# A change to a kernel

A Trainium2 kernel in raw Bass. Each change is traced through the code before it is run; then its result is given, and at the end why.

## The inputs

From the reference program:

~~~python
D_MODEL = 1024
BATCH = 1
SEQ = 256
DEPTH = 2
CHUNK = 64
EPS = 1e-6
HEAD_DIM = 64
ATTN_WIDTH = D_MODEL // 2
ATTN_HEADS = ATTN_WIDTH // HEAD_DIM
ROPE_DIM = HEAD_DIM // 4
ROPE_THETA = 500000.0
IDX_HEADS = 4
IDX_DIM = 64
IDX_SCALE = (IDX_DIM ** -0.5) * (IDX_HEADS ** -0.5)
TOPK_MAX = 256
QBLOCK = 64
CONV_WIDTH = D_MODEL // 2
CONV_GROUPS = 8
CONV_K = 3
N_BRANCH = 2
MLP_HIDDEN = 4 * D_MODEL
PROJ_SIZES = (ATTN_WIDTH, ATTN_WIDTH, ATTN_WIDTH, IDX_HEADS * IDX_DIM, IDX_DIM, IDX_HEADS,
              CONV_WIDTH, CONV_WIDTH, CONV_WIDTH, N_BRANCH * D_MODEL)
IN_COLS = sum(PROJ_SIZES)
DEPTH_2 = 1
N_HEADS_A = 8
N_KV_A = 2
GROUP_A = N_HEADS_A // N_KV_A
N_HEADS_B = 8
WINDOW = 128
WIN_BLOCK = 128
T5_BUCKETS = 32
T5_MAX_DIST = 128
GRID_W = 64
NA_ROWS = 8
NA_COLS = 16
PEER_HEADS = 8
PEER_KEYS = 128
N_EXPERTS = PEER_KEYS * PEER_KEYS
PEER_QDIM = 256
PEER_HALF = PEER_QDIM // 2
PEER_TOPK = 16
PEER_CHUNK = 128
NEG = -1e30
W_QA = N_HEADS_A * HEAD_DIM
def setup_inputs(seed=0):
    out = dict(first_inputs(seed))
    for name, value in second_inputs(seed + 1).items():
        if name != "x":
            out[name + "_2"] = value
    return out
def setup_inputs(seed=0):
    import zlib
    import numpy as np
    out = dict(_drawn_inputs(seed))
    spreads = {}
    factors = {'norm1_g_2': 4.387,
     'sink_a_2': 64.0,
     'out_norm_a_2': 58.667,
     'out_norm_b_2': 51.328,
     'final_g_2': 23.235,
     'norm2_g_2': 13.419}
    for name, (base, spread) in spreads.items():
        noise = np.random.default_rng([zlib.crc32(name.encode()), seed]).standard_normal(out[name].shape)
        drawn = base * np.exp(spread * noise) if base else spread * noise
        out[name] = __import__('jax').numpy.asarray(drawn.astype(out[name].dtype))
    for name, factor in factors.items():
        out[name] = (out[name] * factor).astype(out[name].dtype)
    return out
~~~

## The kernel

This version passes the check below. Parts that the changes do not touch are left out, as marked.

~~~python
import math
import numpy as np
from contextlib import ExitStack
import concourse.bass as bass
from concourse import mybir
F32 = mybir.dt.float32
F32R = mybir.dt.float32r
U32 = mybir.dt.uint32
ALU = mybir.AluOpType
ACT = mybir.ActivationFunctionType
AX = mybir.AxisListType
ENG = mybir.EngineType
P = 128
T, D = 256, 1024
NT, KD = T // P, D // P
# ... lines 16 to 23 left out
HID = 4 * D
# ... lines 25 to 53 left out
class Line:
    def __init__(self, eng, sem):
        self.eng, self.sem, self.n, self.seen = eng, sem, 0, {}
    def wait(self, *marks):
        for mark in marks:
            if mark is None:
                continue
            sem, value = mark
            if isinstance(value, int):
                if self.seen.get(sem.name, 0) >= value:
                    continue
                self.seen[sem.name] = value
            self.eng.wait_ge(sem, value)
    def done(self, instruction):
        instruction.then_inc(self.sem, 1)
        self.n += 1
        return self.sem, self.n
    def go(self, marks, method, *args, **kw):
        self.wait(*marks)
        return self.done(method(*args, **kw))
    def restart(self):
        self.n, self.seen = 0, {}
def build(nc, stream, x_in, gains2, gain_cols, conv_w, w_ada, b_ada, c_cols, kept_in, rope_in, na_mask_in,
          t5_in, t5_hot, rpb_pad, sinks, sub_keys, gain_out, out):
    ctx = ExitStack()
    with ctx:
        def sb(c, name, shape, dt=F32):
            return c.enter_context(nc.sbuf_tensor(name, shape, dt))
        def sem(name):
            return ctx.enter_context(nc.semaphore(name))
        t5_dram = nc.dram_tensor("t5_by_distance", [1, H * T5_W], F32, kind="Internal").ap()
        t5_rows = nc.dram_tensor("t5_rows", [P, H * T5_W], F32, kind="Internal").ap()
        rpb_rows = nc.dram_tensor("rpb_rows", [GRID_W, H * NA_DR * P], F32, kind="Internal").ap()
        x_dram = nc.dram_tensor("x_parked", [NT, P, D], F32, kind="Internal").ap()
        ada_dram = nc.dram_tensor("ada_rows", [ADA_GROUPS, D], F32, kind="Internal").ap()
        raw = sb(ctx, "raw", [P, RING, PIECE])
        w_hi = sb(ctx, "w_hi", [P, RING, PIECE], F32R)
        w_lo = sb(ctx, "w_lo", [P, RING, PIECE], F32R)
        sb(ctx, "gap_before_u", [P, U_SHIFT])
        u_hi = sb(ctx, "u_hi", [P, KD, T], F32R)
        u_lo = sb(ctx, "u_lo", [P, KD, T], F32R)
        sb(ctx, "gap_behind_u", [P, U_REST])
        a_hi = sb(ctx, "a_hi", [P, 2, T], F32R)
        a_lo = sb(ctx, "a_lo", [P, 2, T], F32R)
        kept = sb(ctx, "kept", [P, 2 * P + PT + 2 * LAYERS * KD])
        ident, iota, iota16 = kept[:, 0:P], kept[:, P:2 * P], kept[:, 2 * P:2 * P + PT]
        gains = kept[:, 2 * P + PT:].rearrange("p (g k) -> p g k", g=2 * LAYERS)
        first_gain = gains[:, 0, :]
        st = sb(ctx, "st", [P, 10, NT])
        rm = sb(ctx, "rm", [P, 4, NT])
        c_col, c_tmp = sb(ctx, "c_col", [P, KD]), sb(ctx, "c_tmp", [P, 2, KD])
        one, one_r = sb(ctx, "one", [P, 1]), sb(ctx, "one_r", [P, 1], F32R)
        c_col = c_col[:, :]
        bank = [ctx.enter_context(nc.psum_tensor(f"bank{i}", [P, 512], F32)) for i in range(8)]
        landed = [sem(f"landed{i}") for i in range(RING)]
        s_hi = sem("s_hi")
        s_split = sem("s_split")
        s_used = sem("s_used")
        s_relu = sem("s_relu")
        s_act = sem("s_act")
        s_kept, s_cw, s_rope, s_c = (sem(n) for n in (
            "s_kept", "s_cw", "s_rope", "s_c"))
        s_t5, s_t5w, s_t5b, s_na, s_gain2, s_sink, s_naw, s_sk = (sem(n) for n in (
            "s_t5", "s_t5w", "s_t5b", "s_na", "s_gain2", "s_sink", "s_naw", "s_sk"))
        s_wada = [sem(f"s_wada{i}") for i in range(ADA_RING)]
        s_biased = sem("s_ada_biased")
        s_ada = sem("s_ada")
        s_ahi, s_alo = sem("s_ada_hi"), sem("s_ada_lo")
        s_asum = sem("s_ada_sum")
        s_row = sem("s_ada_row")
        s_stored = sem("s_ada_stored")
        s_free = sem("s_ada_row_free")
        s_ada1, s_ada2 = sem("s_ada_norm1"), sem("s_ada_rest")
        s_x = [sem(f"s_x{i}") for i in range(2 * NT)]
        s_t5r = sem("s_t5r")
        s_t5c = sem("s_t5c")
        s_park, s_back, s_out = sem("s_park"), sem("s_back"), sem("s_out")
        s_z = sem("s_z")
        s_chain = sem("s_chain")
        s_eq = sem("s_eq")
        s_hs = sem("s_hs")
        s_g = sem("s_g")
        s_m = sem("s_m")
        s_kept_g = sem("s_kept_g")
        s_mu = sem("s_mu")
        s_ah = sem("s_ah")
        s_al = sem("s_al")
# ... lines 141 to 147 stand in the diff
        bank_marks = [[None, None], [None, None]]
        def dyn(k):
            return at["quads"] * k
        def split_hi(c):
            s = c % RING
            nc.scalar.wait_ge(landed[s], dyn(16) + 16 * (c // RING + 1))
            if c >= RING:
                nc.scalar.wait_ge(s_used, dyn(RING) + (c - RING + 1))
            nc.scalar.activation(w_hi[:, s, :], raw[:, s, :], ACT.Copy).then_inc(s_hi, 1)
        def split_lo(c):
            s = c % RING
            nc.vector.wait_ge(s_hi, dyn(RING) + (c + 1))
            nc.vector.tensor_tensor(w_lo[:, s, :], raw[:, s, :], w_hi[:, s, :].bitcast(F32),
                                    ALU.subtract).then_inc(s_split, 1)
        def split(c):
            split_hi(c)
            split_lo(c)
        def next_piece(last=False):
            c = at["piece"]
            at["piece"] = c + 1
            if not last:
                split(c + AHEAD)
            nc.tensor.wait_ge(s_split, dyn(RING) + (c + 1))
            return c % RING
        def used(instruction):
            instruction.then_inc(s_used, 1)
# ... lines 174 to 199 left out
        def piece_a(o, lhs, ks, width, first, final, banks=()):
            s = next_piece()
            for j, k in enumerate(ks):
                for tt in range(NT):
# ... lines 204 to 206 left out
                    for n in range(width // 512):
                        col = j * width + n * 512
# ... lines 209 to 211 left out
                        if last and width == D:
                            bank_marks[tt][n] = PE.done(i) if tt + n < NT else None
            m = used(i)
            if final and width == D:
# ... lines 216 to 220 left out
        norm_late, junk_mark, got_sums = [], [None], [None]
# ... lines 222 to 226 left out
                M.matmul(bank[b][:, :], one_r[:, 0:1].to_broadcast([P, P]), one_r[:, 0:1].to_broadcast([P, 512]),
                         start=True, stop=True, skip_group_check=True)
        def transposes(b, sources, marks):
            take(b)
            PE.wait(*marks)
            for j, src in enumerate(sources):
                i = M.transpose(bank[b][:, j * P:(j + 1) * P], src, ident)
            return PE.done(i)
        def split_bank(src, hi, lo, mark, extra=()):
            m = AC.go((mark, *extra), S.activation, hi, src, ACT.Copy)
            return VE.go((m, mark), V.tensor_tensor, lo, src, hi.bitcast(F32), ALU.subtract), m
        def root(ss, n, m, width=1):
            v, minus_half, y, t = (ss[:, j, 0:n] for j in (1, 2, 3, 4))
            guess = ROOT_GUESS + 0.5 * math.log2(width) * 2 ** 23
            m1 = VE.go((m,), V.tensor_scalar, y.bitcast(U32), v.bitcast(U32), -0.5, guess, ALU.mult, ALU.add)
            m = VE.go((m,), V.tensor_scalar, minus_half, v, -0.5 / width, None, ALU.mult)
            VE.wait(m1)
            marks = [m] * n
            for _ in range(3):
                for i in range(n):
                    c = slice(i, i + 1)
                    marks[i] = VE.go((marks[i],), V.scalar_tensor_tensor, t[:, c], y[:, c], minus_half[:, c], y[:, c],
                                     ALU.mult, ALU.mult)
                for i in range(n):
                    c = slice(i, i + 1)
# ... lines 252 to 257 stand in the diff
                m = AC.go((marks[tt][n], junk_mark[0]), S.activation, junk, src[:, tt, cols], ACT.Square,
# ... lines 259 to 267 stand in the diff
            if scale is None:
                m = VE.go((bank_marks[tt][n],), V.tensor_tensor, cols, cols, bank[b][:, :], ALU.add)
            else:
                m = VE.go((bank_marks[tt][n], scale[1]), V.scalar_tensor_tensor, cols, bank[b][:, :],
                          scale[0][:, tt:tt + 1], cols, ALU.mult, ALU.add)
            free[b] = (m,)
            return m
        def held_pieces(count, lhs, acc, steps, whole=False, ahead=True):
            c = at["piece"]
            next_piece(not ahead)
            at["piece"] += count - 1
            for tt in range(NT):
                for n in range(2):
                    cols = slice(n * 512, (n + 1) * 512)
                    for j in range(count):
                        if tt == n == 0 and j:
                            nc.tensor.wait_ge(s_split, dyn(RING) + (c + j + 1))
                        s = (c + j) % RING
                        i = mm3(acc[tt][n], *lhs(j, tt), w_hi[:, s, cols], w_lo[:, s, cols],
                                whole and j == 0, j == count - 1)
                        if tt + n == NT:
                            i.then_inc(s_used, 1)
                    bank_marks[tt][n] = PE.done(i) if tt + n < NT else (s_used, dyn(RING) + (c + count))
                    next(steps, None)
            return list(range(c + AHEAD + 1, c + AHEAD + count))
        def added_and_turned(count, lhs, acc, x, gain, first_bank, scale=None):
            marks, turned, ready = [[None, None], [None, None]], {}, []
            turn_bank = (first_bank, 9 - first_bank, 6, 7, 0, 1, 2, 3)
            def turn(k, tt):
                if tt == 0:
                    take(turn_bank[k])
                PE.wait(marks[tt][k // 4], (s_kept, 16))
                i = M.transpose(bank[turn_bank[k]][:, tt * P:(tt + 1) * P], x[:, tt, k * P:(k + 1) * P], ident)
                if tt == NT - 1:
                    turned[k] = PE.done(i)
            def lower(k):
                src = bank[turn_bank[k]][:, 0:T]
                m1 = AC.go((turned[k],), S.activation, u_hi[:, k, :], src, ACT.Copy, scale=gain[:, k:k + 1])
# ... lines 306 to 309 left out
            def steps():
                marks[0][0] = add_chunk(x, 0, 0, scale)
                yield
                marks[0][1] = add_chunk(x, 0, 1, scale)
                squares(x, space_junk, 5, marks, 0)
                yield
                marks[1][0] = add_chunk(x, 1, 0, scale)
# ... lines 317 to 319 left out
                marks[1][1] = add_chunk(x, 1, 1, scale)
# ... lines 321 to 336 left out
            return ready, marks
# ... lines 338 to 343 left out
        def attention(tt, nk, q, k, v, bias, bias_mark, buf, o, marks, pairs, sink=None):
            p, pt = buf["p"], buf["pt"]
            mx, nm, sm, ri, es = (buf["rows"][:, j, :] for j in range(5))
            for hp in range(H // 2):
                sbank = buf["score_banks"][hp]
                take(sbank)
                PE.wait(*marks)
# ... lines 351 to 353 left out
                m = PE.done(i)
# ... lines 355 to 369 left out
            if sink is not None:
                e_m = AC.go((m,), S.activation, es, es, ACT.Exp)
            for h in range(H):
                m1 = AC.go((m,), S.activation, p[:, h, 0:nk], p[:, h, 0:nk], ACT.Exp,
# ... lines 374 to 383 left out
            for kt in range(nk // P):
                for g in range(2):
# ... lines 386 to 392 left out
                    else:
                        e1 = AC.go((t, buf.get("pt_free")), S.activation, dst, src, ACT.Copy)
# ... lines 395 to 407 left out
            t = PE.done(i)
# ... lines 409 to 414 left out
            buf["done"] = m
# ... lines 416 to 421 left out
        ph1 = ctx.enter_context(ExitStack())
        x = sb(ph1, "x", [P, NT, D])
        xn = sb(ph1, "xn", [P, NT, D])
        space = sb(ph1, "space", [P, 4, D])
# ... lines 426 to 431 left out
        gains_b = sb(ph1, "gains_b", [P, 2, D])
        gate1 = sb(ph1, "gate1", [P, D])
        gcol = sb(ph1, "gcol", [P, 2, KD])
        acol = sb(ph1, "acol", [P, 4, KD])
        st2, sst = sb(ph1, "st2", [P, 6, NT]), sb(ph1, "sst", [P, 2, 6, NT])
# ... lines 437 to 483 left out
        G.wait_ge(s_x[1], 16)
        G.dma_start(hot, t5_hot).then_inc(s_t5, 16)
        G.dma_start(t5, t5_in).then_inc(s_t5, 16)
        G.dma_start(c_col, c_cols).then_inc(s_c, 16)
        G.dma_start(rope_t[:, :, :].rearrange("p a n -> p (a n)"), rope_in).then_inc(s_rope, 16)
        G.dma_start(cw_all[:, :, :], conv_w).then_inc(s_cw, 16)
        nc.vector.memset(prod[:, :, 0:TAPS - 1], 0.0)
        G.wait_ge(s_t5c, 1)
        G.dma_start(t5_dram.rearrange("a (h n) -> (a h) n", h=H), t5_row).then_inc(s_t5w, 16)
        def after_piece(n):
            G.wait_ge(s_used, n)
        G.wait_ge(s_t5w, 16)
        for j in range(8):
            after_piece(20 + 2 * j)
            n = GRID_W // 8
            G.dma_start(rpb_rows[j * n:(j + 1) * n], rpb_pad.partition_broadcast(n).rearrange(
                "p a n -> p (a n)")).then_inc(s_naw, 16)
        for j in range(8):
            after_piece(20 + 2 * (8 + j))
            n = P // 8
            G.dma_start(t5_rows[j * n:(j + 1) * n], t5_dram.partition_broadcast(n).rearrange(
                "p a n -> p (a n)")).then_inc(s_t5r, 16)
        def after_tile(n):
            G.wait_ge(s_relu, n)
        def load_ada(layer, n):
            k = layer * ADA_PER_LAYER * KD + n
            if k >= ADA_RING:
                G.wait_ge(s_ada, k - ADA_RING + 1)
            G.dma_start(ada_raw[:, n % ADA_RING, :], w_ada[k]).then_inc(s_wada[n % ADA_RING], 16)
        def start_ada(layer):
            after_tile(layer * KH + 1)
        def store_ada(g):
            G.wait_ge(s_row, g + 1)
            G.dma_start(ada_dram[g:g + 1, :], ada_row).then_inc(s_stored, 16)
            G.wait_ge(s_stored, 16 * (g + 1))
            G.dma_start(ada_dram[g:g + 1, :], b_ada[g:g + 1, :], accum_op=ALU.add).then_inc(s_biased, 16)
            G.sem_inc(s_free, 1)
        G.sem_inc(s_free, 1)
        start_ada(0)
        for g in range(ADA_PER_LAYER):
            for k in range(KD):
                load_ada(0, g * KD + k)
            if g:
                store_ada(g - 1)
        store_ada(ADA_PER_LAYER - 1)
        x_marks = [[(s_x[tt], 16)] * 2 for tt in range(NT)]
        space_junk = work[:, :, :].rearrange("p a n -> p (a n)")
        ones = VE.go((), V.memset, one[:, :], 1.0)
        ones = VE.go((ones,), V.tensor_copy, one_r[:, :], one[:, :])
        PE.wait(ones)
        keep_clock(4, 20)
        split_hi(0)
        split_lo(0)
        u_ready = []
        for k, b in enumerate((5, 0, 1, 2, 3, 6, 7, 4)):
            i = transposes(b, [x[:, tt, k * P:(k + 1) * P] for tt in range(NT)], (*x_marks[0], *x_marks[1], (s_kept, 16)))
            m1 = AC.go((i, (s_kept, 16)), S.activation, u_hi[:, k, :], bank[b][:, 0:T], ACT.Copy,
                       scale=first_gain[:, k:k + 1])
            m = VE.go((m1, i, (s_kept, 16)), V.scalar_tensor_tensor, u_lo[:, k, :], bank[b][:, 0:T],
                      first_gain[:, k:k + 1], u_hi[:, k, :].bitcast(F32), ALU.mult, ALU.subtract)
            free[b] = (m1, m)
            u_ready.append((m1, m))
        for c in range(1, AHEAD):
            split(c)
        for tt in range(NT):
            got_sums[0] = squares(x, space_junk, 5, x_marks, tt)
        for layer in range(LAYERS):
            U = (u_hi, u_lo)
            got = {}
            def main_part():
                plan = [("iq", iqT, 0, 2), ("ik", ikT, 0, 1), ("k", kT, 0, 2), ("k", kT, 2, 2),
                        ("q", qT, 0, 2), ("q", qT, 2, 2)]
                for n, (name, dst, f, parts) in enumerate(plan):
                    b = 5 - n % 2
                    take(b)
# ... lines 559 to 562 left out
                    if name == "ik":
                        m = AC.go((m,), S.activation, ikT[0:DH + 32, :], bank[b][0:DH + 32, 0:T], ACT.Copy)
                    else:
                        m = AC.go((m,), S.activation, dst[:, f:f + 2, :].rearrange("p a n -> p (a n)"), bank[b][:, :],
# ... lines 567 to 576 left out
                for tt in range(NT):
                    mv = AC.go((m, got["rm"]), S.activation, v_sb[:, tt, :], bank[tt][:, :], ACT.Copy,
# ... lines 579 to 582 left out
                for f in (0, 2):
                    for name in ("cC", "ch"):
# ... lines 585 to 589 left out
                        if name == "cC":
                            mc = AC.go((m, got.get("prod")), S.activation, cc[:, 0, :], bank[b][:, :], ACT.Copy)
# ... lines 592 to 622 left out
                def sigmoid_part(f, m):
                    got["gate"] = AC.go((m,), S.activation, gate[:, f:f + 2, :], gate[:, f:f + 2, :], ACT.Tanh,
                                        scale=0.5)
                for f in range(0, 2 * KD, 2):
# ... lines 627 to 639 left out
                    if layer == 0 and f == 0:
                        mc = AC.go(((s_c, 16),), S.activation, c_tmp[:, 0, :], c_col, ACT.Tanh, scale=0.5)
# ... lines 642 to 667 left out
            def side_part():
                m = token_roots(got_sums[0])
                VE.go((m,), V.tensor_copy, rm[:, 0, :], st[:, 3, :])
                VE.go((m,), V.scalar_tensor_tensor, rm[:, 1, :], st[:, 3, :], DH ** -0.5 * IH ** -0.5, st[:, 3, :],
                      ALU.mult, ALU.mult)
                got["rm"] = VE.go((m,), V.tensor_scalar, rm[:, 2, :], st[:, 3, :], DH ** -0.5, None, ALU.mult)
# ... lines 674 to 685 left out
                t = PE.done(i)
                m = AC.go((t, got_sums[0]), S.activation, R, bank[6][:, 0:T], ACT.Copy)
# ... lines 688 to 698 left out
                t = got["iw"] = PE.done(i)
                for tt in range(NT):
                    iw_m = AC.go((t, got["rm"]), S.activation, iw[:, tt, :], bank[6][:, tt * 32:tt * 32 + IH],
# ... lines 702 to 708 left out
                for tt in range(NT):
# ... lines 710 to 721 left out
                    t = PE.done(i)
                    sc = score[:, tt, 0:nk]
                    for j in range(2):
                        m = AC.go((t, got["rot", 0], got["rot", 1]), S.activation, rot[:, j, 0:2 * nk],
# ... lines 726 to 765 left out
                for tt in range(NT):
# ... lines 767 to 776 left out
                    t = transposes(7, [o_sb[:, tt, k * P:(k + 1) * P] for k in range(KW)],
                                   (buf["done"],))
# ... lines 779 to 788 left out
            def split_merged(g):
                src = cc[:, g % 2, :].rearrange("p (a n) -> p a n", a=2)
                hi, lo = u_hi[:, 2 * g:2 * g + 2, :], u_lo[:, 2 * g:2 * g + 2, :]
                m1 = AC.go((merged[g], u_read), S.activation, hi, src, ACT.Copy, scale=0.5)
# ... lines 793 to 819 left out
            for k in range(KD - held):
                PE.wait(*u_marks[k // 2])
                piece_a(acc, U, (k,), D, k == 0, False)
# ... lines 823 to 895 left out
            got_sums[0] = squares(x, space_junk, 5, x_sums, 1)
            m = token_roots(got_sums[0])
            m = VE.go((m,), V.tensor_tensor, rm[:, 3, :], st[:, 3, :], st[:, 3, :], ALU.mult)
# ... lines 899 to 937 left out
            if layer < LAYERS - 1:
                u_ready, x_sums = added_and_turned(*last_downs, x, gains[:, layer + 1, :], 5, mlp_scale)
                got_sums[0] = squares(x, space_junk, 5, x_sums, 1)
# ... lines 941 to 955 left out
        G.wait_ge(s_naw, 16 * 8)
        G.wait_ge(s_t5r, 16 * 8)
        start_ada(LAYERS - 1)
        G.dma_start(gcol[:, :, :], gain_cols).then_inc(s_gain2, 16)
        row = H * NA_DR * P
        def load_bias_b(half, h):
            G.dma_start(
# ... lines 963 to 965 left out
        def load_column(j, g, done):
            G.dma_start(acol[:, j, :], ada_dram[g:g + 1, :].rearrange("a (k p) -> p (a k)", p=P),
                        allow_slow_non_contiguous=True).then_inc(done, 16)
        G.wait_ge(s_biased, 16 * ADA_PER_LAYER)
        for j in range(2):
            load_column(j, j, s_ada1)
        for n in range(ADA_PER_LAYER * KD):
            load_ada(LAYERS - 1, n)
            if n == 6:
                G.dma_start(na_mask[:, :], na_mask_in).then_inc(s_na, 16)
                G.dma_start(sink[:, :], sinks.partition_broadcast(P)).then_inc(s_sink, 16)
            if n >= 8:
                load_bias_b((n - 8) // H, (n - 8) % H)
            if n == KD + 3:
                G.dma_start(bias_a[:, :, :], bass.AP(tensor=t5_rows.tensor, offset=P - 1,
                                                     ap=[[H * T5_W - 1, P], [T5_W, H], [1, BIAS_W]])
                            ).then_inc(s_t5b, 16)
            if n == 2 * KD + 3:
                G.dma_start(gains_b[:, :, :], gains2.partition_broadcast(P)).then_inc(s_gain2, 16)
# ... lines 985 to 987 left out
        G.wait_ge(s_biased, 16 * ADA_GROUPS)
        G.dma_start(gate1[:, :], ada_dram[2:3, :].partition_broadcast(P).rearrange(
# ... lines 990 to 998 left out
        def diagonals(r):
            for tt in range(NT):
                m = VE.go((r, (s_kept, 16)), V.tensor_scalar, diag[:, tt, :], ident, st[:, 3, tt:tt + 1], None, ALU.mult)
                got["diag", tt] = m
        def modulated_to_u(src, marks, scaled, j, on_act):
# ... lines 1004 to 1010 left out
            for k, (b, col) in enumerate(place):
                if col == 0:
                    take(b)
                for tt in range(NT):
                    PE.wait(got["diag", tt], *marks[tt])
                    i = M.matmul(bank[b][:, col + tt * P:col + (tt + 1) * P], src[:, tt, k * P:(k + 1) * P],
                                 diag[:, tt, :], start=True, stop=True, skip_group_check=True)
                turned.append(PE.done(i))
            for k, (b, col) in enumerate(place):
# ... lines 1020 to 1022 left out
                if k % 2 == on_act:
                    m = AC.go((i, scaled, *old, *marks_b), S.activation, hT[:, k % 4, :], tile,
# ... lines 1025 to 1028 left out
                m1 = AC.go((m,), S.activation, u_hi[:, k, :], hT[:, k % 4, :], ACT.Copy)
# ... lines 1030 to 1044 left out
            x_marks[tt][n] = add_chunk(x, tt, n, mlp_scale)
            g_marks[tt][n] = VE.go((x_marks[tt][n], (s_gain2, 32)), V.tensor_tensor, xn[:, tt, cols],
                                   x[:, tt, cols], gains_b[:, 0, cols], ALU.mult)
        def sums():
            for tt in range(NT):
                for n in range(2):
                    sum_of(tt, n)
                    square_of(x, 5, x_marks, tt, n)
                    if tt + n < NT:
                        square_of(xn, 7, g_marks, tt, n)
                    yield
        def square_of(src, row, marks, tt, n):
            cols = slice(n * 512, (n + 1) * 512)
            junk_mark[0] = AC.go((marks[tt][n], junk_mark[0]), S.activation, space_lo[0], src[:, tt, cols], ACT.Square,
                                 accum_out=st[:, row + n, tt:tt + 1])
            return junk_mark[0]
        splits = held_pieces(*last_downs, sums())
        take(5)
        keep_clock(5, 25)
        m = VE.go((g_marks[1][1],), V.scalar_tensor_tensor, space_lo[1], xn[:, 1, 512:], 1.0, xn[:, 1, 512:],
                  ALU.mult, ALU.mult, accum_out=st[:, 8, 1:2])
        VE.wait(m, junk_mark[0])
        m1 = VE.go((m,), V.tensor_tensor, st[:, 0, :], st[:, 5, :], st[:, 6, :], ALU.add)
        m = VE.go((m,), V.tensor_tensor, st[:, 9, :], st[:, 7, :], st[:, 8, :], ALU.add)
        m1 = VE.go((m1,), V.tensor_scalar, st2[:, 1, :], st[:, 0, :], 1.0 / D, EPS, ALU.mult, ALU.add)
        m = VE.go((m,), V.tensor_scalar, st[:, 4, :], st[:, 9, :], 1.0 / D, None, ALU.mult)
# ... lines 1071 to 1077 stand in the diff
        split_lo(splits[1])
        U = (u_hi, u_lo)
        def own_scale(tt, r):
            got["r1", tt] = VE.go((r, *g_marks[tt]), V.scalar_tensor_tensor, x[:, tt, :], x[:, tt, :],
                                  st2[:, 3, tt:tt + 1], gains_b[:, 0, :], ALU.mult, ALU.mult)
        def masked(n):
            c = BIAS_W // GRID_W
            bb = bias_b[:, 2 * n:2 * n + 2, :].rearrange("p h (q c) -> p (h q) c", c=GRID_W)
            got["bias_b"] = VE.go(((s_na, 16 * (1 + 2 * H)),), V.tensor_tensor, bb, bb,
                                  na_mask[:, :].unsqueeze(1).to_broadcast([P, 2 * c, GRID_W]), ALU.add)
        bufs = [{**buf, "score_banks": (0, 1), "turn_banks": (6, 0)},
                {"p": p2, "pt": xn[:, :, :].rearrange("p t (h n) -> p t h n", h=H), "rows": rows2,
                 "score_banks": (2, 3), "turn_banks": (7, 2)}]
        def unit(tt, kind, q, k, v, bias, bias_mark, o, ready, order, turn_banks, out_bank, limit=None):
            own = bufs[tt]
            p, pt = own["p"], own["pt"]
            mx, nm, sm, ri, es = (own["rows"][:, j, :] for j in range(5))
            for hp, heads in enumerate(order):
                sbank = own["score_banks"][hp % 2]
                take(sbank)
                PE.wait(*(got[name] for name in ready[hp]))
                for e, h in enumerate(range(H)[heads]):
                    i = M.matmul(bank[sbank][:, e * T:(e + 1) * T], q(h), k(h), start=True, stop=True,
                                 skip_group_check=True)
                m = PE.done(i)
                m = VE.go((m, *bias_mark, own.get("p_free")), V.scalar_tensor_tensor, p[:, heads, :],
# ... lines 1104 to 1116 left out
            for h in range(H):
                m1 = AC.go((m,), S.activation, p[:, h, :], p[:, h, :], ACT.Exp, bias=nm[:, h:h + 1],
# ... lines 1119 to 1121 left out
            if limit is not None:
                e_m = AC.go((e_m,), S.activation, es, es, ACT.Exp)
# ... lines 1124 to 1128 left out
            marks = []
            for kt in range(NT):
                for g in range(2):
# ... lines 1132 to 1137 left out
                    else:
                        m = AC.go((i, own.get("pt_free")), S.activation, dst, src, ACT.Copy)
                    free[b] = (m,)
                    marks.append(m)
# ... lines 1142 to 1145 left out
            PE.wait(*marks, got[("vat", "vb")[kind]])
            for h in range(H):
# ... lines 1148 to 1150 left out
                if kind and tt and h == H // 2 - 1:
                    yield
            i = PE.done(i)
# ... lines 1154 to 1158 left out
            got["squares", kind, tt] = AC.go((m,), S.activation, junk[:, tt, :], o, ACT.Square,
                                             accum_out=sst[:, kind, 0, tt:tt + 1])
            yield
            cols = slice(kind * W, (kind + 1) * W)
            og_m = VE.go((m, got["r", kind, tt], own.get("og_free")), V.scalar_tensor_tensor, og[:, tt, :], o,
                         sst[:, kind, 3, tt:tt + 1], gains_b[:, 1, cols], ALU.mult, ALU.mult)
# ... lines 1165 to 1169 left out
            m2, m1 = split_bank(bank[b][:, :].rearrange("p (k n) -> p k n", k=KW),
                                mx_hi[:, kind * KW:(kind + 1) * KW, rows],
                                mx_lo[:, kind * KW:(kind + 1) * KW, rows], i)
            free[b] = (m1, m2)
            got["mixed", kind, tt] = (m1, m2)
# ... lines 1175 to 1191 left out
        def turned_va():
# ... lines 1193 to 1196 left out
            i = PE.done(i)
# ... lines 1198 to 1200 left out
        def evicted(b, dst, n, m):
            m = AC.go((m,), S.activation, dst, bank[b][:, 0:n], ACT.Copy)
            free[b] = (m,)
            return m
        def project():
# ... lines 1206 to 1218 left out
            take(5)
            m = piece_b([bank[5][:, 0:T]], *U)
            got["va"] = evicted(5, vaT[:, :], T, m)
            yield
            for f in range(KW):
                b = 4 + f % 2
                take(b)
                piece_b([bank[b][:, 0:T]], *U)
                yield
                m = piece_b([bank[b][:, T:2 * T]], *U)
                AC.go((m,), S.activation, kT[:, f, :], bank[b][:, 0:T], ACT.Copy)
                m = AC.go((m,), S.activation, qbT[:, f, :], bank[b][:, T:2 * T], ACT.Copy)
                free[b] = (m,)
                got["qb", f] = m
                yield
            for g in range(KD // 2):
                m = piece_a([[bank[4][:, :]], [bank[5][:, :]]], U, (2 * g, 2 * g + 1), 512,
                            g == 0, g == KD // 2 - 1, (4, 5) if g == 0 else ())
                if g < KD // 2 - 1:
                    yield
            for tt in range(NT):
                mv = AC.go((m,), S.activation, v_sb[:, tt, :], bank[4 + tt][:, :], ACT.Copy)
                free[4 + tt] = (mv,)
            got["vb"] = mv
            yield
        def branch_scales(kind, tiles):
# ... lines 1245 to 1251 stand in the diff
            rows, cols = slice(tt * P, (tt + 1) * P), slice(n * 512, (n + 1) * 512)
            return mm3(bank[2 * tt + n][:, :], mx_hi[:, k, rows], mx_lo[:, k, rows], w_hi[:, s, cols], w_lo[:, s, cols],
                       k == 0, k == KD - 1)
        def add_out(tt, n):
            cols = slice(n * 512, (n + 1) * 512)
            b = 2 * tt + n
            m = VE.go((got["out", tt, n], ada_rest, got.get(("hT", n))), V.tensor_tensor, added[:, n, :], bank[b][:, :],
                      gate1[:, cols], ALU.mult)
            free[b] = (m,)
            m = VE.go((m, got["r1", tt]), V.tensor_tensor, x[:, tt, cols], x[:, tt, cols], added[:, n, :], ALU.add)
            got["hT", n] = m
            x_marks[tt][n] = m
        added = hT[:, :, :].rearrange("p (n a) m -> p n (a m)", n=2)
        main, a0, a1, b0, b1 = project(), unit_a(0), unit_a(1), unit_b(0), unit_b(1)
        beside = {3: (a0,), 4: (a1,), 5: (a0,), 6: (a1, a0), 7: (a0, a1), 8: (a1,), 9: (a0,),
                  10: (a1, a0), 11: (a1, a0), 12: (a1, b0), 13: (a0, a1), 14: (a0, a1, b0), 15: (b1, b0),
                  16: (b1,), 17: (b0, b1)}
        for n, _ in enumerate(main):
            if n == 6:
                turned_va()
# ... lines 1272 to 1278 stand in the diff
                branch_scales(0, slice(0, NT))
            for u in beside.get(n, ()):
                next(u, None)
        for u in (a0, a1):
            run(u)
        acc_banks()
        for tt in range(NT):
            PE.wait(*got["mixed", 0, tt])
        for k, side in enumerate(((b0,), (b1,), (b0, b1))):
            s = next_piece()
            for tt in range(NT):
                for n in range(2):
                    i = out_part(s, k, tt, n)
            used(i)
            for u in side:
                next(u)
        s = next_piece()
        for n in range(2):
            out_part(s, KW - 1, 0, n)
        next(b0)
        next(b1)
        for n in range(2):
            i = out_part(s, KW - 1, 1, n)
        used(i)
        branch_scales(1, slice(0, 1))
        next(b0)
# ... lines 1305 to 1318 left out
        got["out", 0, 0] = PE.done(i)
        add_out(0, 0)
        for j in range(KW):
            if j == KW // 2:
                run(b1)
                square_of(x, 5, x_marks, 0, 0)
            i = out_part(slot[j], KW + j, 0, 1)
        got["out", 0, 1] = PE.done(i)
        add_out(0, 1)
        square_of(x, 5, x_marks, 0, 1)
        PE.wait(*got["mixed", 1, 1])
        for j in range(KW // 2):
            for n in range(2):
                i = out_part(slot[j], KW + j, 1, n)
            i.then_inc(s_used, 1)
        at["piece"] = c + KW
        split_hi(c + KW)
        split_lo(c + KW)
        for n in range(2):
            for j in range(KW // 2, KW):
                i = out_part(slot[j], KW + j, 1, n)
                if n:
                    i.then_inc(s_used, 1)
            got["out", 1, n] = (s_used, dyn(RING) + (c + KW)) if n else PE.done(i)
            if not n:
                split_hi(c + KW + 1)
            add_out(1, n)
# ... lines 1346 to 1352 stand in the diff
        h2_ready = modulated_to_u(x, x_marks, scaled, 1, 1)
        split_lo(c + KW + 2)
        ph1.close()
        Z = sb(ctx, "Z", [P, PK * T])
        sel = sb(ctx, "sel", [P, 3, T])
        GROUP = 4
        rows_a = sb(ctx, "rows_a", [P, 2, GROUP, P])
        fresh = sb(ctx, "fresh", [P, 2, T])
        rows_b = [a[:, :, :].rearrange("p a (e n) -> p (a e) n", n=P) for a in (a_hi, a_lo)]
        qhT = Z[:, 0:N_QUERY * T].rearrange("p (f t) -> p f t", t=T)
        skT = Z[:, N_QUERY * T:N_QUERY * (T + PK)].rearrange("p (f n) -> p f n", n=PK)
        at_tail = [PH * SEL_PIECES * T]
        def tail(n):
            at_tail[0] += n
            assert at_tail[0] <= PK * T
            return Z[:, at_tail[0] - n:at_tail[0]]
        scores = tail(PH * 4 * PK).rearrange("p (h n) -> p h n", h=PH)
        hs, hs2, cand, cand2, eq = tail(512), tail(512), tail(512), tail(512), tail(512)
        val = tail(64).rearrange("p (a n) -> p a n", a=4)
        idx = tail(64).rearrange("p (a n) -> p a n", a=4)
        idxf = tail(64).rearrange("p (t s n) -> p t s n", t=2, s=2)
        pick = tail(64).rearrange("p (a n) -> p a n", a=2)
        pick_hl, pick_f = tail(64), tail(64)
        best = tail(NT * P).rearrange("p (t n) -> p t n", t=NT)
        rowcol = tail(2 * NT * P).rearrange("p (s t n) -> p s t n", s=2, t=NT)
        smx = tail(2 * NT * PH).rearrange("p (a n) -> p a n", a=2)
        AC.wait((s_park, 16))
# ... lines 1380 to 1382 left out
        for f in range(2):
            m = AC.go((pair[f],), S.activation, qhT[:, f, :], bank[4 + f][:, 0:T], ACT.Copy)
# ... lines 1385 to 1387 left out
        def key_scores(h):
# ... lines 1389 to 1396 left out
            m = VE.go((PE.done(i),), V.tensor_copy, scores[:, h, :], bank[b][:, :])
            free[b] = (m,)
            return m
        for f in range(2, N_QUERY, 2):
# ... lines 1401 to 1404 left out
            m = AC.go((m,), S.activation, qhT[:, f:f + 2, :].rearrange("p a n -> p (a n)"),
# ... lines 1406 to 1415 left out
        CH = Line(nc.vector, s_chain)
# ... lines 1417 to 1495 left out
        def exponentials():
# ... lines 1497 to 1499 left out
            got["exp"] = AC.go((m,), S.activation, best.rearrange("p t n -> p (t n)"), cand[:, 0:NT * P], ACT.Exp)
        shares = best.rearrange("p t (h k) -> p (t h) k", k=PT)
        def weigh():
# ... lines 1503 to 1513 left out
            t = PE.done(i)
# ... lines 1515 to 1523 left out
        scores_read = VE.done(V.memset(rows_a[:, 0, 0, 0:1], 0.0))
        AC.wait(scores_read)
# ... lines 1526 to 1528 left out
        AC.wait(got["sel"])
# ... lines 1530 to 1560 left out
        def map_of(g, tiles):
            return bank[6 + g % 2][:, :].rearrange("p (t j) -> p j t", t=GROUP)[:, tiles, :]
# ... lines 1563 to 1622 left out
        def apply_last(tiles):
            V.wait_ge(s_g, groups)
            zt = by_tile[:, tiles, tokens(groups - 1)]
            V.tensor_tensor(zt, zt, map_of(groups - 1, tiles), ALU.mult).then_inc(s_m, 1)
# ... lines 1627 to 1630 left out
        def weighted(q, tile, read, hi=a_hi, lo=a_lo):
# ... lines 1632 to 1661 left out
        xr = Z[:, 0:NT * D].rearrange("p (t n) -> p t n", t=NT)
        g2, gf = Z[:, NT * D:(NT + 1) * D], Z[:, (NT + 1) * D:(NT + 2) * D]
        yo = Z[:, (NT + 2) * D:(2 * NT + 2) * D].rearrange("p (t n) -> p t n", t=NT)
        S.dma_start(xr, x_dram.rearrange("t p d -> p t d")).then_inc(s_back, 16)
        S.wait_ge(s_biased, 16 * ADA_GROUPS)
        S.dma_start(g2, ada_dram[ADA_GROUPS - 1:ADA_GROUPS, :].partition_broadcast(P).rearrange("p a n -> p (a n)")).then_inc(s_back, 16)
        S.dma_start(gf, gain_out.partition_broadcast(P).rearrange("p a n -> p (a n)")).then_inc(s_back, 16)
        expert_down(0, PK - RING)
        for j in range(2):
            weighted(j, PK - 2 + j, None, u_hi, u_lo)
        VE.wait((s_back, 48))
        marks, done = [[None, None], [None, None]], {}
        spare = Z[:, (2 * NT + 2) * D:(2 * NT + 2) * D + 512]
        def ends():
            for tt in range(NT):
                for n in range(2):
                    cols = slice(n * 512, (n + 1) * 512)
                    m = VE.go((bank_marks[tt][n],), V.tensor_tensor, yo[:, tt, cols], bank[2 * tt + n][:, :],
                              g2[:, cols], ALU.mult)
                    m = VE.go((m,), V.tensor_tensor, xr[:, tt, cols], xr[:, tt, cols], yo[:, tt, cols], ALU.add)
                    done["squares"] = AC.go((m, done.get("squares")), S.activation, spare, xr[:, tt, cols], ACT.Square,
                                            accum_out=st[:, 5 + n, tt:tt + 1])
                    marks[tt][n] = VE.go((m,), V.tensor_tensor, yo[:, tt, cols], xr[:, tt, cols], gf[:, cols],
                                         ALU.mult)
                    yield
        tail_tiles = [(a_hi, a_lo, 1), (u_hi, u_lo, 0), (u_hi, u_lo, 1)]
        def last_parts(j, tt):
            M.wait_ge(s_al, PK - 2 + j)
# ... lines 1690 to 1696 stand in the diff
                if n:
                    m1 = AC.go((m, marks[tt][n]), S.activation, yo[:, tt, cols], yo[:, tt, cols], ACT.Copy,
                               scale=st[:, 3, tt:tt + 1])
                else:
                    m1 = VE.go((m, marks[tt][n]), V.tensor_scalar, yo[:, tt, cols], yo[:, tt, cols],
                               st[:, 3, tt:tt + 1], None, ALU.mult)
                nc.sync.wait_ge(*m1)
                nc.sync.dma_start(out[tt * P:(tt + 1) * P, cols], yo[:, tt, cols]).then_inc(s_out, 16)
        nc.sync.wait_ge(s_out, 16 * NT * 2)
def pieces_b(w):
    k, f = w.shape[0] // P, w.shape[1] // P
    return w.reshape(k, P, f, P).transpose(2, 1, 0, 3).reshape(f, P, k * P)
def pieces_b4(w):
    return w.reshape(KW, P, KD // 2, 2, P).transpose(2, 1, 3, 0, 4).reshape(KD // 2, P, PIECE)
def pieces_a(w):
    return w.reshape(-1, P, w.shape[1])
def pieces_v(w):
    return w.reshape(KD // 2, 2, P, W).transpose(0, 2, 1, 3).reshape(KD // 2, P, PIECE)
def interleaved(up, down):
    order = [up[0], up[1]]
    for j in range(KH - 4):
        order += [up[j + 2], down[j]]
    return np.stack(order + [up[KH - 2], up[KH - 1]] + [down[j] for j in range(KH - 4, KH)])
def weight_stream(a):
    parts = []
    cuts = np.cumsum([W, W, W, IH * DH, DH, IH, W, W, W, 2 * D])
    for l in range(LAYERS):
        q, k, v, iq, ik, iw, cb, cc, ch, g = np.split(a["w_in"][l], cuts[:-1], axis=1)
        parts += [pieces_b(iq), pieces_b(np.concatenate([ik, iw, np.zeros((D, P - DH - IH), np.float32)], 1)), pieces_b(k), pieces_b(q), pieces_v(v)]
# ... lines 1726 to 1731 left out
    qa = qa.reshape(D, 2, KW, DH).transpose(0, 2, 1, 3).reshape(D, W)
# ... lines 1733 to 1736 left out
    v = a["v_experts_2"][0].reshape(PK, P, D).transpose(1, 0, 2)
    return np.concatenate(parts + [u, v])
def ada_pieces(a):
    w = a["w_ada_2"][0].reshape(KD, P, ADA_GROUPS, D).transpose(2, 0, 1, 3)
    return w.reshape(ADA_GROUPS * KD, P, D), a["b_ada_2"][0].reshape(ADA_GROUPS, D)
# ... lines 1742 to 1775 left out
def kernel(**inputs):
# ... lines 1777 to 1784 left out
    arrays = {
# ... lines 1786 to 1803 left out
        "gain_out": a["final_g_2"].reshape(1, D),
# ... lines 1805 to 1807 left out
    args = {k: nc.dram_tensor(k, v.shape, F32, kind="ExternalInput").ap() for k, v in arrays.items()}
    out = nc.dram_tensor("out", (T, D), F32, kind="ExternalOutput").ap()
    build(nc, out=out, **args)
    r = run_bass_kernel_spmd(nc, [arrays], core_ids=[0])
    return r.results[0]["out"].reshape(1, T, D)
~~~

## The check

Each version is built for the chip and then run in the instruction-level simulator with its race detector on. The run must end, and the outputs must be finite and agree with the reference within bounds. A version can fail by a data race, a semaphore race, a deadlock, NaN or inf, wrong values, a read of memory that it has not written, or a refusal by the build. The simulator fills memory that was never written with NaN and refuses most reads of bytes that still belong to an earlier tile. The race detector takes semaphore waits and drains, with what follows from them, as order. Queue order serves between TensorE's matmuls and transposes, except in the row-tile case below; on another engine it does not order a compute instruction's write after an earlier compute instruction's read, whatever the distance. It also counts as data races, when nothing orders them, two engines on one PSUM bank and 32-partition quadrant, reads included; two matmuls from different row tiles of one tiling mode into one bank and quadrant; and two Pool instructions in which different Q7 cores both read or both write the same 16 partitions, the cores being counted from each operand's start partition. A wait on an engine's compute instruction covers its earlier compute instructions. Most reads of SBUF or PSUM bytes last written under another tensor's name are refused, padding included.

## Change 1, to the kernel above

~~~diff
--- before.py
+++ after.py
@@ -141,7 +141,9 @@
         PE = Line(nc.tensor, sem("s_pe"))
         AC = Line(nc.scalar, sem("s_ac"))
         VE = Line(nc.vector, sem("s_ve"))
-        lines = (PE, AC, VE)
+        PL = Line(nc.gpsimd, sem("s_pl"))
+        lines = (PE, AC, VE, PL)
+        minus_half = sb(ctx, "minus_half", [P, 2])
         compute = bass.OrderedEngineSet([ENG.PE, ENG.Activation, ENG.DVE])
         V, S, M, G = nc.vector, nc.scalar, nc.tensor, nc.gpsimd
         at = {"piece": 0, "quads": 0}
@@ -252,6 +254,8 @@
                     marks[i] = VE.go((marks[i],), V.scalar_tensor_tensor, y[:, c], t[:, c], 1.5, y[:, c],
                                      ALU.add, ALU.mult)
             return marks[n - 1]
+        def power_root(ss, n, m, width=1):
+            return PL.go((m,), G.tensor_tensor, ss[:, 3, 0:n], ss[:, 1, 0:n], minus_half[:, 0:n], ALU.pow)
         def squares(src, junk, row, marks, tt):
             for n in range(2):
                 cols = slice(n * 512, (n + 1) * 512)
@@ -259,9 +263,9 @@
                           accum_out=st[:, row + n, tt:tt + 1])
                 junk_mark[0] = m
             return m
-        def token_roots(m):
+        def token_roots(m, of=None):
             m = VE.go((m,), V.scalar_tensor_tensor, st[:, 1, :], st[:, 5, :], D * EPS, st[:, 6, :], ALU.add, ALU.add)
-            return root(st, NT, m, D)
+            return (of or root)(st, NT, m, D)
         def add_chunk(x, tt, n, scale=None):
             b = 2 * tt + n
             cols = x[:, tt, n * 512:(n + 1) * 512]
@@ -1071,7 +1075,7 @@
         m = VE.go((m, m1), V.scalar_tensor_tensor, st[:, 1, :], st2[:, 1, :], EPS, st[:, 4, :],
                   ALU.mult, ALU.add)
         mean_mark = m1
-        diagonals(root(st, NT, m))
+        diagonals(power_root(st, NT, m))
         split_hi(splits[0]), split_hi(splits[1])
         split_lo(splits[0])
         h_ready = modulated_to_u(xn, g_marks, scaled, 0, 0)
@@ -1245,7 +1249,7 @@
             marks = [got["squares", kind, tt] for tt in range(NT)[tiles]]
             m = VE.go(marks, V.tensor_scalar, sst[:, kind, 1, tiles], sst[:, kind, 0, tiles], 1.0 / W, EPS,
                       ALU.mult, ALU.add)
-            m = root(sst[:, kind, :, tiles], len(marks), m)
+            m = power_root(sst[:, kind, :, tiles], len(marks), m)
             for tt in range(NT)[tiles]:
                 got["r", kind, tt] = m
         def out_part(s, k, tt, n):
@@ -1272,7 +1276,7 @@
             if n < 4:
                 masked(n)
             if n == 4:
-                r1_mark = root(st2, NT, mean_mark)
+                r1_mark = power_root(st2, NT, mean_mark)
             if n in (5, 6):
                 own_scale(n - 5, r1_mark)
             if n == 13:
@@ -1346,7 +1350,7 @@
             square_of(x, 5, x_marks, 1, n)
         take(5)
         keep_clock(5, 20)
-        diagonals(token_roots(junk_mark[0]))
+        diagonals(token_roots(junk_mark[0], power_root))
         split_lo(c + KW + 1)
         S.dma_start(x_dram.rearrange("t p d -> p t d"), x[:, :, :]).then_inc(s_park, 16)
         split_hi(c + KW + 2)
@@ -1690,7 +1694,7 @@
             return [a[:, tail_tiles[j][2], tt * P:(tt + 1) * P] for a in tail_tiles[j][0:2]]
         held_pieces(3, last_parts, acc, ends(), ahead=False)
         assert at["piece"] == N_PIECES, (at["piece"], N_PIECES)
-        m = token_roots(done["squares"])
+        m = token_roots(done["squares"], power_root)
         for tt in range(NT):
             for n in range(2):
                 cols = slice(n * 512, (n + 1) * 512)
~~~

### Trace

1. Hunks in order.
 - Hunk 1 adds the line `PL` (semaphore `s_pl`, engine gpsimd), extends `lines`, and allocates SBUF tensor `minus_half`, [P, 2] fp32, 8 bytes per partition.
 - Hunk 2 adds `power_root`: one Pool `tensor_tensor` with `ALU.pow`, reading row 1 of `ss` and `minus_half`, writing row 3.
 - Hunk 3 gives `token_roots` a parameter `of`, with default `root`.
 - Hunk 4 uses it on `st` in the first `diagonals`.
 - Hunk 5 uses it on `sst[:, kind, :, tiles]` in `branch_scales`.
 - Hunk 6 uses it on `st2` at n == 4.
 - Hunk 7 uses it in the second `diagonals`, through `token_roots`.
 - Hunk 8 uses it in the final norm, through `token_roots`.

2. Hunk 1, the `lines` tuple. `restart` sets `n` and `seen` to zero. At which point are the lines restarted, and is `s_pl` cleared there? The deciding lines are left out. Every call to `power_root` stands after the layer loop: the first is in `diagonals(power_root(st, NT, m))`, behind the last held pieces. Up to there `PL.n` is 0 and nothing increments `s_pl`, so a restart or clear of it changes no count. The set `compute` still holds PE, Activation and DVE, and no Pool compute instruction was added among the layer code. Nothing faulty shows here.

3. Hunk 1, `minus_half`. Who writes its bytes? In the old text the name occurs only inside `root`: `v, minus_half, y, t = (ss[:, j, 0:n] for j in (1, 2, 3, 4))`. That is a local name bound to row 2 of `ss`. The write `VE.go((m,), V.tensor_scalar, minus_half, v, -0.5 / width, None, ALU.mult)` therefore goes to row 2 of `st`, `st2` or `sst`, not to the new tensor.
 Could a left-out line write it? Left-out lines are unchanged, and the outer name did not exist before, so an unchanged line of `build` could not have used it in passing code.
 Could a hunk write it? The line shifts account for the whole diff: +2 after hunk 1, +4 after hunk 2, and the headers stay at +4 from 1071/1075 to 1690/1694. No memset is among the added lines. The memsets printed are for `one`, `prod` and `rows_a`. The tensor has no writer at all.

4. Hunk 2, first execution. `minus_half[:, 0:n]` with n = 2 reads both columns on 128 partitions. `PL.go((m,), ...)` waits only on the VectorE mark for `st[:, 1, :]`. The second operand is unwritten SBUF, which the simulator fills with NaN. If the read were let through, a power with exponent NaN would give NaN in `st[:, 3, :]`, then `diagonals` would multiply `ident` by it, and the matmuls in `modulated_to_u` would spread it. The first illegitimate event is the read of memory never written; NaN results would be its consequence. `minus_half` sits behind `one_r` and is allocated on `ctx`, so no earlier named tensor lends it defined contents.

5. Operand rules for the same instruction. Both inputs and the output are in SBUF, so the ban on GpSimd touching PSUM is not met. All are fp32, [P, 2] or [P, 1], starting at partition 0. Whether `ALU.pow` is accepted as a Pool `tensor_tensor` operation the Trainium skill does not say; no printed line decides it either.

6. Order around the Pool instruction. Does it overwrite row 3 while an earlier reader is live? For `st`, readers of row 3 in the loop's printed lines are VectorE instructions (`rm` copies and products), and the mark m from VectorE covers them. At the second `diagonals`, the earlier readers were the VectorE `diag` writes, again covered by the VectorE mark. At the end, the readers of the previous `st[:, 3]` are those same `diag` instructions.
 The new result is consumed by `VE.go((r, (s_kept, 16)), ...)`, by `own_scale` with `r`, by `og_m` with `got["r", kind, tt]`, and at the end by both engines with m. Each of these waits on `s_pl`. In the other direction, row 1 of `st` is rewritten by `token_roots` after VectorE has waited on the Pool mark in `diagonals`. No race is evident.

7. Pool queue position. Before the first power instruction, Pool must pass its DMA program, including `G.wait_ge(s_biased, 16 * ADA_GROUPS)`. Those groups need the ada work of the last layer, `s_row` and `s_ada`. Does any of that stand behind the first `diagonals`? The printed start of that work is `start_ada(LAYERS - 1)`, released by `s_relu` in the MLP; where the last row is produced is in left-out lines. No printed line makes a cycle. The work belongs to the MLP before `held_pieces(*last_downs, sums())`, so a deadlock is only an unproved possibility.

8. Hunks 3, 7 and 8, the width. `token_roots` forms `st[:, 1, :]` as sum0 + D * EPS + sum1, that is D times (mean + EPS). The old `root(..., D)` has the step y * (1.5 - 0.5 / D * v * y * y), whose fixed point is sqrt(D / v). `power_root` accepts `width` and never uses it: with a proper exponent it would give 1 / sqrt(v), smaller by sqrt(1024) = 32. In hunk 8 row 3 scales `yo` directly before the DMA to `out`, so the output would be 32 times too small. That is a second certain fault, hidden behind the first.

9. Hunks 4, 5 and 6, the width again. Here `st[:, 1]`, `sst[:, kind, 1]` and `st2[:, 1]` already hold mean plus EPS, through 1.0 / D or 1.0 / W, and the default width is 1. The scale is right for these three, apart from the unwritten exponent. With `slice(0, 1)` in `branch_scales(1, ...)` n is 1 and the operand is `minus_half[:, 0:1]`, equally unwritten.

10. Space. The growth is 8 bytes per partition plus any padding; the totals are not printed, so no sum is formed.

11. Weighing. The exponent tensor is allocated and read but never filled, on every schedule, and it is met at the first `power_root`, well before the final norm. The missing factor 32 would show only as wrong values later. The NaN would be a product of the unwritten read, so the forecast is a read of memory never written, with NaN as the nearest alternative label.

Verdict before the run: it reads memory that it has not written, or goes out of bounds (chance of passing: 2 in 100).

### Result

The version read memory that it had not written, or went out of bounds.

~~~text
RuntimeError: Attempt to read data for sbuf tensor minus_half (id: 22) accessed memory that's uninitialized
~~~

## Trying a fix

Steps 3 and 4 found it: `minus_half` in the message (its id 22) is the [P, 2] tensor of hunk 1. The repair below supplies -0.5 there ahead of every VectorE mark that `power_root` waits on; step 8's factor for width D belongs in `power_root`.

~~~diff
--- before.py
+++ after.py
@@ -256,4 +256,6 @@
             return marks[n - 1]
         def power_root(ss, n, m, width=1):
+            if width != 1:
+                m = VE.go((m,), V.tensor_scalar, ss[:, 1, 0:n], ss[:, 1, 0:n], 1.0 / width, None, ALU.mult)
             return PL.go((m,), G.tensor_tensor, ss[:, 3, 0:n], ss[:, 1, 0:n], minus_half[:, 0:n], ALU.pow)
         def squares(src, junk, row, marks, tt):
@@ -493,4 +495,5 @@
         G.dma_start(cw_all[:, :, :], conv_w).then_inc(s_cw, 16)
         nc.vector.memset(prod[:, :, 0:TAPS - 1], 0.0)
+        nc.vector.memset(minus_half[:, :], -0.5)
         G.wait_ge(s_t5c, 1)
         G.dma_start(t5_dram.rearrange("a (h n) -> (a h) n", h=H), t5_row).then_inc(s_t5w, 16)
~~~

The VectorE memset precedes every mark on which `power_root` waits, and a wait on a compute instruction covers earlier compute instructions of that engine, so both columns are written and ordered. Dividing row 1 by D turns the power into sqrt(D / v), as `root` gave. One counted VectorE instruction is added at each of two calls. The left-out Pool waits and any left-out restart of `lines` remain the larger risk, through a deadlock or a wrong count of `s_pl`. Chance of passing: 77 in 100.

The patched version passed the check.

The pass confirms that `minus_half` is written and ordered at all `power_root` calls, in the build and the simulator; the patched version was not run on a chip. It cures the fault. The width line was not tested alone, and its need rests on arithmetic. Each of the two calls with width D keeps one VectorE scaling beside the Pool power. The forecast's worry over left-out Pool waits and restarts did not come true.

## Why change 1 failed

The deciding rule comes from the check: most reads of bytes that were never written are refused, that of a `tensor_tensor` operand included. Before the change, `root` obeyed it by itself: VectorE wrote row 2 of `ss` from the immediate `-0.5 / width` before reading it.

A chip would be harmed too (not run): nothing in the code sets the exponent, so row 3 would be a power with leftover SBUF contents, and every norm built on it would be arbitrary.

The trace in hindsight. The forecast was right, by the right cause, and step 3 decided it. Step 8's factor of 32 holds by arithmetic, since sqrt(1024) = 32; no run shows its effect alone, but the patched version supplies the factor. The factor is exact for row 3 only: step 8's output 32 times too small leaves out that hunk 7 would also have changed what the expert branch adds to `xr` before the final norm. Step 9 is loose on the first `diagonals`: `st[:, 1, :]` there is `st2[:, 1, :]` times `EPS` plus `st[:, 4, :]`, which is EPS × (mean + EPS) plus the mean square of `xn`. Its conclusion that width 1 fits stands. Step 5's doubt about `ALU.pow` on Pool and step 7's about deadlock are settled for the build and the simulator by the patched version, not for a chip. Steps 2 and 7 leaned on left-out lines.

To carry over. When a change adds a constant tensor as an operand, find the write to that tensor itself, and do not count a write through a local variable of the same name. When a new root replaces one that took a `width`, check that the width is still applied.
